# A change to a kernel

A Trainium2 kernel in raw Bass. Each change is traced through the code before it is run; then its result is given, and at the end why.

## The inputs

From the reference program:

~~~python
D_MODEL = 1024
BATCH = 1
SEQ = 512
DEPTH = 2
MEM_LEN = 256
D_FF = 2816
D_CONV = 512
CONV_WIDTH = 31
D_SGU = 512
SGU_GROUPS = 4
SGU_CHUNK = 128
SGU_GROUP_DIM = D_SGU // SGU_GROUPS
NSA_HEADS = 8
NSA_KV_GROUPS = 2
NSA_HEADS_PER_GROUP = NSA_HEADS // NSA_KV_GROUPS
NSA_HEAD_DIM = 64
CMP_LEN = 32
CMP_STRIDE = 16
SEL_BLOCK = 64
TOP_N = 16
WINDOW = 512
Q_BLOCK = 128
X_HEADS = 4
X_HEAD_DIM = 128
N_BRANCHES = 3
NEG_INF = -1e30
FORCE_SCORE = 1e4
EPS = 1e-6
COLS_CONV = 2 * D_CONV
COLS_SGU = 2 * D_SGU
COLS_Q = NSA_HEADS * NSA_HEAD_DIM
COLS_KV = 3 * 2 * NSA_KV_GROUPS * NSA_HEAD_DIM
COLS_NSA_GATE = NSA_HEADS * 3
COLS_MERGE = N_BRANCHES * D_MODEL
IN_COLS = COLS_CONV + COLS_SGU + COLS_Q + COLS_KV + COLS_NSA_GATE + COLS_MERGE
SPLITS = [COLS_CONV,
          COLS_CONV + COLS_SGU,
          COLS_CONV + COLS_SGU + COLS_Q,
          COLS_CONV + COLS_SGU + COLS_Q + COLS_KV,
          COLS_CONV + COLS_SGU + COLS_Q + COLS_KV + COLS_NSA_GATE]
~~~

The reference program's inputs, by name, type and shape:

~~~text
x: float32 [1, 512, 1024]
mem: float32 [1, 256, 1024]
norm_ffn1: float32 [2, 1024]
ffn1_wi: float32 [2, 1024, 5632]
ffn1_wo: float32 [2, 2816, 1024]
norm_mix: float32 [2, 1024]
w_in: float32 [2, 1024, 6424]
conv_w: float32 [2, 31, 512]
conv_b: float32 [2, 512]
conv_ln_g: float32 [2, 512]
conv_ln_b: float32 [2, 512]
conv_out: float32 [2, 512, 1024]
sgu_norm: float32 [2, 512]
sgu_ws: float32 [2, 4, 128, 128]
sgu_b: float32 [2, 4, 128]
sgu_out: float32 [2, 512, 1024]
nsa_q_norm: float32 [2, 64]
nsa_k_norm: float32 [2, 3, 64]
cmp_pe: float32 [2, 2, 32, 64]
cmp_w1: float32 [2, 2, 2048, 64]
cmp_w2: float32 [2, 2, 64, 64]
nsa_out: float32 [2, 512, 1024]
w_out: float32 [2, 1024, 1024]
norm_xattn: float32 [2, 1024]
mem_norm: float32 [2, 1024]
xq: float32 [2, 1024, 512]
xkv: float32 [2, 1024, 1024]
xq_norm: float32 [2, 128]
xk_norm: float32 [2, 128]
xo: float32 [2, 512, 1024]
norm_ffn2: float32 [2, 1024]
ffn2_wi: float32 [2, 1024, 5632]
ffn2_wo: float32 [2, 2816, 1024]
~~~

## The kernel

This version passes the check below. Parts that the changes do not touch are left out, as marked.

~~~python
from contextlib import ExitStack
import concourse.bass as bass
from concourse import mybir
F32 = mybir.dt.float32
F32R = mybir.dt.float32r
BF16 = mybir.dt.bfloat16
ALU = mybir.AluOpType
ACT = mybir.ActivationFunctionType
AX_X = mybir.AxisListType.X
P = 128
EPS = 1e-6
NEG = -1e30
def trunk(nc, x, mem, norm_ffn1, ffn1_wi, ffn1_wo, norm_mix, w_in, conv_w, conv_b, conv_ln_g,
# ... lines 14 to 16 left out
    _, T, D = x.shape
    L = norm_ffn1.shape[0]
    M = mem.shape[1]
    F = ffn1_wo.shape[1]
    CONV_W, DC = conv_w.shape[1:]
    GROUPS, CHUNK = sgu_b.shape[1:]
    DS = sgu_norm.shape[1]
    DH = nsa_q_norm.shape[1]
    XDH = xq_norm.shape[1]
    CMP_LEN = cmp_pe.shape[2]
    HEADS = nsa_out.shape[1] // DH
    KVG = 2
# ... lines 29 to 32 left out
    KD = D // P
    KB = DC // P
    TT = T // P
# ... lines 36 to 40 left out
    PAIRS = HEADS // KVG
# ... lines 42 to 47 left out
    U_CONV = U_KV + 6
    U_SGU = U_CONV + 6
    U_QP = U_SGU + 8
# ... lines 51 to 60 stand in the diff
    ctx = ExitStack()
    with ctx:
        def sb(name, shape, dt=F32):
            return ctx.enter_context(nc.sbuf_tensor(name, shape, dt))
        raw = sb("raw", [P, 2, KD, P])
        wH = sb("wH", [P, 4, KD, P], F32R)
        wL = sb("wL", [P, 4, KD, P], F32R)
        xT = sb("xT", [P, KD, T])
        gxH = sb("gxH", [P, KD, T], F32R)
        gxL = sb("gxL", [P, KD, T], F32R)
        hH = sb("hH", [P, 8, T], F32R)
        hL = sb("hL", [P, 8, T], F32R)
        big = sb("big", [P, 8 * T])
        convb = sb("convb", [P, 4 * (T + CONV_W - 1) + 4 * T])
        qT = sb("qT", [P, 4, T])
        kT = sb("kT", [P, 2, T])
        VW = DH + 1
        vtok = sb("vtok", [P, 4, 4 * VW])
        prob = sb("prob", [P, 6 * T])
        pc = sb("pc", [P, 2, KVG, TT, 32])
# ... lines 81 to 89 stand in the diff
        sq = sb("sq", [P, 2, T])
        tb = sb("tb", [P, 2, T])
        tab = sb("tab", [P, T])
        wsT = sb("wsT", [P, 4, P])
        wsn = sb("wsn", [P, 4, P])
        bbc = sb("bbc", [P, 4, P])
        ident = sb("ident", [P, P])
        ones = sb("ones", [P, P])
# ... lines 98 to 101 left out
        eps = sb("eps", [P, 1])
        w2 = sb("w2", [P, 2, DH])
# ... lines 104 to 117 stand in the diff
        NP_ROWS = 126
        NPAR = NP_ROWS + 4 * CONV_W
# ... lines 120 to 129 left out
        vG = big[:, 4 * T:8 * T].rearrange("p (j t) -> p j t", j=4)
        mrg = big[:, :].rearrange("p (j t) -> p j t", j=8)
# ... lines 132 to 144 stand in the diff
        def xnorm_tile(h, gx, k):
            return (gx if k < 4 else h)[:, k, :]
        ctab = convb[:, 0:4 * P].rearrange("p (a c) -> p a c", a=4)
        G_F1, G_MIX, G_X, G_MEM, G_F2 = 0, 8, 16, 24, 32
        P_CB, P_LG, P_LB, P_SG = 40, 44, 48, 52
        P_XQ, P_XK, P_NQ, P_NK, P_PE, P_CW = 56, 57, 58, 59, 62, NP_ROWS
        def col(c, rows=slice(0, P)):
            return par[rows, c:c + 1]
# ... lines 153 to 159 stand in the diff
        def pair_col(s):
            return s // TT, COLS[s % TT]
        def probs(s):
            w = T if s % 2 == 0 else T // 2
            at = 0 if s % 2 == 0 else 4 * T
# ... lines 165 to 171 left out
        order, seq = [], []
# ... lines 173 to 194 left out
        def gate_unit(n):
            return U_G + (n if n < 2 else 2 * n - 1)
        def branch_unit_of(n):
            return U_G + (2 * n + 2 if n < 23 else 47)
# ... lines 199 to 211 stand in the diff
            return ctx.enter_context(nc.semaphore(name))
        def risen(s, layer, n):
            per_layer, lead = rises[s.name]
            return layer * per_layer + (lead + n)
        landed = [sig(f"landed{i}", 32 * (U // 2)) for i in range(2)]
        split_h = sig("split_h", U)
        split_l = sig("split_l", U, 2)
        unit_mm = sig("unit_mm", U, 4)
        evac = sig("evac", U, 4)
        gx_h = sig("gx_h", 4 * KD)
        gx_l = sig("gx_l", 4 * KD)
# ... lines 223 to 230 stand in the diff
        small = sig("small", 16 * 10)
        memld = sig("memld", 16 * 1)
# ... lines 233 to 275 left out
        mem_sc = sig("mem_sc", 1)
        mem_tr = sig("mem_tr", 4)
        mem_h = sig("mem_h", 4)
# ... lines 279 to 291 stand in the diff
        xk_ok = sig("xk_ok", 2)
# ... lines 293 to 306 left out
        def _(sp):
# ... lines 308 to 330 left out
            def unit(l, u, i, src, kt=KD):
                s = u % 2
                sp.wait_ge(split_l, risen(split_l, l, u - 1 + 4 * i))
                half = kt // 2
                for h in (1, 0):
                    sp.dma_start(raw[:, s, h * half:(h + 1) * half, :], src(h, half))\
                        .then_inc(landed[s], 16)
# ... lines 338 to 373 left out
            with sp.Fori(0, L) as l:
# ... lines 375 to 412 left out
                for n in range(24):
# ... lines 414 to 416 left out
                    else:
                        sp.wait_ge(split_l, risen(split_l, l, u - 1))
# ... lines 419 to 425 left out
                    if n == 18:
# ... lines 427 to 434 stand in the diff
                ffn(l, U_F2, wi2, wo2)
# ... lines 436 to 440 left out
        def _(pool):
# ... lines 442 to 474 left out
            pool.sem_inc(split_l, risen(split_l, 0, 0))
            def low(l, s, i=0):
                n = rows_of(s)
                pool.wait_ge(split_h, risen(split_h, l, s + 1 + 4 * i))
                pool.tensor_tensor(wL[:, s % 4, 0:n, :], raw[:, s % 2, 0:n, :],
                                   wH[:, s % 4, 0:n, :].bitcast(F32), ALU.subtract)\
                                       .then_inc(split_l, 1)
            def lows(l, first, last):
                with pool.Fori(0, (last - first) // 4) as i:
                    for s in range(4):
                        low(l, first + s, i)
            with pool.Fori(0, L) as l:
# ... lines 487 to 493 stand in the diff
                            break
                        w = col(P_CW + CT * CONV_W + k)
                        if k == 0:
                            pool.tensor_scalar(o, cin[:, CT, 0:T], w, col(P_CB + CT), ALU.mult,
                                               ALU.add)
                        else:
                            pool.tensor_scalar(term, cin[:, CT, k:k + T], w, 0.0, ALU.mult,
                                               ALU.add)
                            pool.drain()
                            pool.tensor_tensor(o, o, term, ALU.add)
                        pool.drain()
                        k += 1
# ... lines 506 to 512 stand in the diff
        @block.tensor
        def _(pe):
            mm = pe.matmul
            def unit(l, u, i, kt, rh, rl, n=T, before=None, between=None):
                s = u % 4
                pe.wait_ge(split_l, risen(split_l, l, u + 1 + 4 * i))
                pe.wait_ge(evac, risen(evac, l, u - 3 + 4 * i))
# ... lines 520 to 534 left out
            def stat(l, s, weights, n=T):
                pe.wait_ge(stat_in, risen(stat_in, l, s + 1 if s < 5 else s))
                mm(pO[:, 0:n], weights[:, :], sacc[:, 0:n], start=True, stop=True)\
                    .then_inc(stat_mm, 1)
            gH, gL = (lambda k: gxH[:, k, :]), (lambda k: gxL[:, k, :])
            def norm_ready(l, n):
                def before(k):
                    pe.wait_ge(gx_l, risen(gx_l, l, KD * n + k + 1))
                return before
# ... lines 544 to 565 left out
            def turn(dst, src, k=P):
                return pe.transpose(dst, src, ident[0:k, 0:k])
# ... lines 568 to 583 left out
            with pe.Fori(0, L) as l:
# ... lines 585 to 748 left out
                    def ready(k):
                        if br == "C":
                            pe.wait_ge(c_l, risen(c_l, l, k + 1))
                        else:
                            pe.wait_ge(br_l, risen(br_l, l, (0 if br == "B" else 4) + k + 1))
# ... lines 754 to 789 left out
                def every(step, piece):
                    done = [0]
                    def between():
                        done[0] += 1
                        if done[0] % step == 0:
                            piece(done[0] // step - 1)
                    return between
                between = every(4, opening)
# ... lines 798 to 801 left out
                for i in range(1, NS + 1):
                    between = every(2, lambda p: attention(i, p))
                    branch(i - 1, between)
                    gate(i + 1, between)
                for n in range(NS, 24):
# ... lines 807 to 917 stand in the diff
                    n = 2 * a + hf
                    if n >= 4:
                        pe.wait_ge(fin_cp, n - 3)
                    for k in range(4):
                        last = turn(pg[:, n % 4, k * P:(k + 1) * P],
# ... lines 923 to 925 left out
        def _(act):
            made = [0]
            def copy(o, i, **kw):
                return act.activation(o, i, ACT.Copy, **kw)
            def split(l, u, i=0):
                s, n = u % 2, rows_of(u)
                act.wait_ge(landed[s], risen(landed[s], l, 32 * (u // 2 + 1) + 64 * i))
                act.wait_ge(unit_mm, risen(unit_mm, l, u - 3 + 4 * i))
                copy(wH[:, u % 4, 0:n, :], raw[:, s, 0:n, :]).then_inc(split_h, 1)
            def ahead(l, u, i=0):
                if u + 3 < U:
                    assert made[0] == u + 3
                    made[0] += 1
                    split(l, u + 3, i)
            def gx_tile(k):
                return gxH[:, k, :]
            def norm(l, n, gain, dst, u0):
                def high(k):
                    act.wait_ge(evac, risen(evac, l, 0 if u0 is None else u0 + k + 1))
                    copy(dst(k), xT[:, k, :], scale=col(gain + k)).then_inc(gx_h, 1)
                def square(k):
                    act.wait_ge(sq_used, risen(sq_used, l, KD * n + k - 1))
                    act.activation(sq[:, k % 2, :], xT[:, k, :], ACT.Square).then_inc(sq_done, 1)
                if u0 is None:
                    for k in range(KD):
                        high(k)
                for k in range(KD):
                    if u0 is not None:
                        ahead(l, u0 + k)
# ... lines 955 to 961 stand in the diff
                for ch, n in enumerate(CH):
                    start = made[0]
                    with act.Fori(0, n // 2) as i:
                        for c in range(2):
                            ahead(l, u + 2 * c, i)
                            act.wait_ge(evac, risen(evac, l, u + 2 * c + 1 + 4 * i))
                            act.activation(sil, tb[:, 0, :], ACT.Silu).then_inc(silu, 1)
                            ahead(l, u + 2 * c + 1, i)
                            act.wait_ge(evac, risen(evac, l, u + 2 * c + 2 + 4 * i))
# ... lines 971 to 981 left out
            with act.Fori(0, L) as l:
# ... lines 983 to 1102 left out
                for i in range(1, NS + 1):
# ... lines 1104 to 1138 left out
                    if i == 7:
# ... lines 1140 to 1144 left out
                        for k in range(KB):
                            copy(hH[:, BR["A"] + k, :], cacc[:, k, :]).then_inc(br_h, 1)
                def merged_high(m):
                    if m == 4:
                        act.wait_ge(unit_mm, risen(unit_mm, l, gate_unit(23) + 1))
                    act.wait_ge(m_in, risen(m_in, l, m + 1))
                    copy(merged_tile(hH, gxH, m), mrg[:, m, :]).then_inc(m_h, 1)
                for m in range(8):
                    if m == 0:
                        pair_high(3)
                    ahead(l, branch_unit_of(NS + m))
                    if NS + 1 + m < 24:
                        merge_gate(NS + 1 + m)
                    if 1 <= m <= 4:
# ... lines 1159 to 1165 stand in the diff
                                           memn[:, a, :], ACT.Square, accum_out=mst[:, a:a + 1])
# ... lines 1167 to 1211 stand in the diff
            TTt, TS, STT = dve.tensor_tensor, dve.tensor_scalar, dve.scalar_tensor_tensor
            def ready(l, u, i=0):
                dve.wait_ge(unit_mm, risen(unit_mm, l, u + 1 + 4 * i))
                return pg[:, u % 4, :]
            def scaled(dst, l, u, by=None):
                bank = ready(l, u)
                return TTt(dst, bank, rstd[:, :] if by is None else by, ALU.mult).then_inc(evac, 1)
# ... lines 1219 to 1225 stand in the diff
                def low(k):
                    dve.wait_ge(gx_h, risen(gx_h, l, KD * n + k + 1))
                    STT(dL(k), xT[:, k, :], col(gain + k), dH(k).bitcast(F32),
                        ALU.mult, ALU.subtract).then_inc(gx_l, 1)
                def add(k):
# ... lines 1231 to 1233 left out
                    if k == 0:
                        dve.tensor_copy(sacc[:, :], sq[:, 0, :]).then_inc(sq_used, 1)
                    else:
                        TTt(sacc[:, :], sacc[:, :], sq[:, k % 2, :], ALU.add).then_inc(sq_used, 1)
# ... lines 1238 to 1257 left out
            def residual(l, u, by):
                def update(k):
                    bank = ready(l, u + k)
                    STT(xT[:, k, :], bank, by, xT[:, k, :], ALU.mult, ALU.add).then_inc(evac, 1)
                return update
# ... lines 1263 to 1289 left out
            for k in range(KD):
                dve.wait_ge(pro_tr, k + 1)
                dve.tensor_copy(xT[:, k, :], pg[:, k % 4, :]).then_inc(pro_cp, 1)
            dve.wait_ge(pro_tr, KD + 1)
            for l in range(L):
                dve.tensor_copy(pall[:, l, 0:NP_ROWS], pT[:, l * P:l * P + NP_ROWS])
# ... lines 1296 to 1307 stand in the diff
                               float(DH) ** -0.5 / slope[j + 4 * e])
            dve.drain().then_inc(evac, risen(evac, 0, 0))
            dve.sem_inc(sq_used, risen(sq_used, 0, 0))
            with dve.Fori(0, L) as l:
                dve.tensor_copy(par[:, :], pall[:, bass.ds(l, 1), :]
# ... lines 1313 to 1319 stand in the diff
                root_of(l, 1, rstd)
                scaled(kvc[:, 0, :], l, U_KV)
                scaled(kvc[:, 1, :], l, U_KV + 1)
# ... lines 1323 to 1332 left out
                def squares(src, n=T):
                    dve.drain()
                    TTt(sacc[:, 0:n], src, src, ALU.mult)
                    stat_given(None)
                def normed(l, s, x_, g, n=T):
                    root_of(l, s, rv, n)
                    return STT(x_, x_, g, rv[:, 0:n], ALU.mult, ALU.mult)
# ... lines 1340 to 1599 left out
                def merged_low(m):
                    dve.wait_ge(m_h, risen(m_h, l, m + 1))
                    TTt(merged_tile(hL, gxL, m), mrg[:, m, :],
                        merged_tile(hH, gxH, m).bitcast(F32), ALU.subtract).then_inc(m_l, 1)
                def memory_low(i):
                    bank = pA[:, i, :]
                    dve.wait_ge(mem_h, risen(mem_h, l, i + 1))
                    for k in range(2):
                        kk = 2 * i + k
                        last = STT(memL[:, kk, :], bank[:, k * M:(k + 1) * M], col(G_MEM + kk),
                                   memH[:, kk, :].bitcast(F32), ALU.mult, ALU.subtract)
                    last.then_inc(mem_l, 1)
                pair_low(3)
                for m in range(8):
                    if NS + 1 + m < 24:
                        gate(NS + 1 + m)
                    branch(NS + m)
# ... lines 1617 to 1692 stand in the diff
                a, hf = divmod(n, 2)
                dve.wait_ge(fin_tr, n + 1)
                dve.tensor_copy(xnat[:, a, hf * T:(hf + 1) * T], pg[:, n % 4, :])\
# ... lines 1696 to 1717 left out
~~~

## The check

Each version is built for the chip and then run in the instruction-level simulator with its race detector on. The run must end, and the outputs must be finite and agree with the reference within bounds. A version can fail by a data race, a semaphore race, a deadlock, NaN or inf, wrong values, a read of memory that it has not written, or a refusal by the build. The simulator fills memory that was never written with NaN and refuses most reads of bytes that still belong to an earlier tile.

## Change 1, to the kernel above

~~~diff
--- before.py
+++ after.py
@@ -51,10 +51,10 @@
     U_NG = U_QP + 4
     U_CONV2 = U_NG + 2
     U_G = U_CONV2 + 2
-    U_WO = U_G + 48
+    U_XKV = U_G + 48
+    U_WO = U_XKV + 8
     U_XQ = U_WO + 8
-    U_XKV = U_XQ + 4
-    U_XO = U_XKV + 8
+    U_XO = U_XQ + 4
     U_F2 = U_XO + 8
     U = U_F2 + FFN
     assert U % 4 == 0
@@ -81,9 +81,11 @@
         att = prob[:, 0:4 * T].rearrange("p (a b t) -> p a b t", a=2, b=2)
         kvc = att[:, 1, :, :]
         tmp3 = sb("tmp3", [P, 3, T])
-        nmx = sb("nmx", [P, TT, 3 * HEADS])
-        nmHL = sb("nmHL", [P, T], F32R)
-        nmH, nmL = nmHL[0:3 * HEADS, :], nmHL[32:32 + 3 * HEADS, :]
+        xnm = sb("xnm", [P, 4, TT])
+        xvar = sb("xvar", [P, TT])
+        xsc = sb("xsc", [P, 4, TT])
+        xb = sb("xb", [P, 4, TT])
+        xden = sb("xden", [P, 2, TT])
         rstd = sb("rstd", [P, T])
         rv = sb("rv", [P, T])
         sacc = sb("sacc", [P, T])
@@ -104,14 +106,12 @@
         hc = sb("hc", [P, 2, 32])
         kcn = sb("kcn", [P, P])
         vcs = sb("vcs", [32, KVG, VW])
-        identR = sb("identR", [P, 3 * HEADS], F32R)
         gates = sb("gates", [P, TT, 3 * HEADS])
         nb = sb("nb", [P, 2, 2, KVG])
         dn = sb("dn", [P, 2, 2, KVG])
         wv = sb("wv", [P, 2, 2, KVG])
         nbc = sb("nbc", [P, KVG, TT])
         wc = sb("wc", [P, KVG, TT])
-        ow = sb("ow", [P, 2, 6])
         g8 = sb("g8", [P, PAIRS + 1])
         islope = sb("islope", [P, PAIRS])
         mst = sb("mst", [P, 2])
@@ -132,13 +132,14 @@
         xnat = big[:, :].rearrange("p (a d) -> p a d", a=TT)
         sil, sr, hb = tmp3[:, 0, :], tmp3[:, 1, :], tmp3[:, 2, :]
         memn = att[:, :, :, :].rearrange("p a b t -> p (a b t)").rearrange("p (a d) -> p a d", a=2)
-        memH = hH[:, 0:4, :].rearrange("p a t -> p (a t)").rearrange("p (k m) -> p k m", k=KD)
-        memL = hL[:, 0:4, :].rearrange("p a t -> p (a t)").rearrange("p (k m) -> p k m", k=KD)
+        memH = gxH[:, 0:4, :].rearrange("p a t -> p (a t)").rearrange("p (k m) -> p k m", k=KD)
+        memL = gxL[:, 0:4, :].rearrange("p a t -> p (a t)").rearrange("p (k m) -> p k m", k=KD)
         kx = kT[:, :, :].rearrange("p a t -> p (a t)").rearrange("p (h m) -> p h m", h=4)
-        vx = vtok[:, :, :].rearrange("p a b -> p (a b)")[:, 0:8 * (XDH + 1)]\
+        vx = vtok[:, :, :].rearrange("p a b -> p (a b)")[:, 0:8 * XDH]\
             .rearrange("p (a h c) -> p a h c", a=2, h=4)
+        xP = prob[:, 0:4 * T].rearrange("p (i c m) -> p i c m", i=2, c=TT)
+        xpt = prob[:, 4 * T:6 * T].rearrange("p (a t) -> p a t", a=2)
         vt = vtok[:, :, :].rearrange("p a (g c) -> p a g c", g=4)
-        o8 = wsT
         pt = sq
         def merged_tile(h, gx, k):
             return (h if k < 4 else gx)[:, k, :]
@@ -153,7 +154,7 @@
         pg = ctx.enter_context(nc.psum_tensor("pg", [P, 4, T], F32))
         pA = ctx.enter_context(nc.psum_tensor("pA", [P, 4, T], F32))
         pS, pT, pO = pA[:, 0:2, :], pA[:, 2, :], pA[:, 3, :]
-        NSTAT = 20
+        NSTAT = 16
         COLS = (3, 0, 2, 1)
         NS = PAIRS * TT
         RING = 2
@@ -199,13 +200,14 @@
         def rows_of(u):
             if U_NG <= u < U_CONV2 or U_XO <= u < U_F2:
                 return 4
-            if U_G <= u < U_WO and u in [branch_unit_of(n) for n in range(24)]:
+            if U_G <= u < U_XKV and u in [branch_unit_of(n) for n in range(24)]:
                 return 4
             return KD
-        order = ["nm"]
-        for h in range(4):
-            order += [(h, 0), (h, 1)] + ([("turn", h - 2)] if h >= 2 else [])
-        XSTEP = {key: n for n, key in enumerate(order + [("turn", 2), ("turn", 3)])}
+        XSTEP = {key: n for n, key in enumerate(
+            [("z", 0), ("z", 1), (0, 0), (0, 1), ("z", 2), (1, 0), (1, 1), ("z", 3),
+             (2, 0), (2, 1), (3, 0), (3, 1)])}
+        def mm_index(n):
+            return n if n < 10 else {12: 10, 13: 11, 15: 12}[n]
         rises = {}
         def sig(name, per_layer, lead=0):
             rises[name] = (per_layer, lead)
@@ -223,8 +225,8 @@
         sq_done = sig("sq_done", 4 * KD)
         sq_used = sig("sq_used", 4 * KD, 2)
         stat_in = sig("stat_in", NSTAT - 1)
-        stat_mm = sig("stat_mm", NSTAT - 2)
-        stat_rt = sig("stat_rt", NSTAT - 2)
+        stat_mm = sig("stat_mm", 13)
+        stat_rt = sig("stat_rt", 13)
         silu = sig("silu", 2 * FT)
         hid_h = sig("hid_h", 2 * FT)
         hid_l = sig("hid_l", 2 * FT)
@@ -279,13 +281,16 @@
         mem_l = sig("mem_l", 4)
         xv_tr = sig("xv_tr", 2)
         xv_cp = sig("xv_cp", 2)
-        xs_mm = sig("xs_mm", 8)
-        xs_out = sig("xs_out", 8)
-        xnm_l = sig("xnm_l", 1)
+        x_sq = sig("x_sq", 4)
+        xs_mm = sig("xs_mm", 4)
         xst_mm = sig("xst_mm", len(XSTEP))
         xst_out = sig("xst_out", len(XSTEP))
+        x_rt = sig("x_rt", 4)
+        x_b = sig("x_b", 4)
+        x_exp = sig("x_exp", 4)
+        x_p = sig("x_p", 4)
         xpv = sig("xpv", 4)
-        xo_out = sig("xo_out", 4)
+        xo_h = sig("xo_h", 4)
         xo_l = sig("xo_l", 4)
         par_in = sig("par_in", 1)
         q_ok = sig("q_ok", PAIRS)
@@ -427,8 +432,8 @@
                         sp.wait_ge(st_mm, risen(st_mm, l, NSTEP))
                         sp.dma_start(memn, mem[0].rearrange("(a p) d -> p a d", p=P))\
                             .then_inc(memld, 16)
-                for u0, w, n, kt in ((U_WO, w_out[l], 8, KD), (U_XQ, xq[l], 4, KD),
-                                     (U_XKV, xkv[l], 8, KD), (U_XO, xo[l], 8, 4)):
+                for u0, w, n, kt in ((U_XKV, xkv[l], 8, KD), (U_WO, w_out[l], 8, KD),
+                                     (U_XQ, xq[l], 4, KD), (U_XO, xo[l], 8, 4)):
                     with sp.Fori(0, n // 4) as i:
                         for c in range(4):
                             unit(l, u0 + c, i, at_col(w, i * (4 * P) + c * P), kt)
@@ -487,7 +492,7 @@
                 lows(l, 0, U_SGU)
                 pool.wait_ge(cin_in, risen(cin_in, l, 1))
                 k, o, term = 0, cacc[:, CT, :], wsn[:, :, :].rearrange("p g t -> p (g t)")
-                for u in range(U_SGU, U_WO):
+                for u in range(U_SGU, U_XKV):
                     low(l, u)
                     for _ in range(1 if u < U_CONV2 else 2):
                         if k == CONV_W:
@@ -506,7 +511,7 @@
                         if k == CONV_W:
                             pool.drain().then_inc(conv_in, 1)
                 assert k == CONV_W
-                lows(l, U_WO, U_XO)
+                lows(l, U_XKV, U_XO)
                 for u in range(U_XO, U_F2):
                     low(l, u)
                 lows(l, U_F2, U)
@@ -807,111 +812,132 @@
                     branch(n)
                     if n + 2 < 24:
                         gate(n + 2)
+                    if n == 21:
+                        pe.wait_ge(mem_sc, risen(mem_sc, l, 1))
+                        for i in range(4):
+                            for k in range(2):
+                                for a in range(2):
+                                    at = (2 * k + a) * P
+                                    kk = 2 * i + k
+                                    last = turn(pA[:, i, at:at + P],
+                                                memn[:, a, kk * P:(kk + 1) * P])
+                            last.then_inc(mem_tr, 1)
+                def mem_ready(k):
+                    pe.wait_ge(mem_l, risen(mem_l, l, k // 2 + 1))
+                def xv_turned(i):
+                    pe.wait_ge(evac, risen(evac, l, U_XKV + 6 + 2 * i))
+                    if i == 1:
+                        pe.wait_ge(xv_cp, risen(xv_cp, l, 1))
+                    for a in range(2):
+                        for hh in range(2):
+                            last = turn(pT[:, (2 * a + hh) * P:(2 * a + hh + 1) * P],
+                                        tb[:, i, hh * M + a * P:hh * M + (a + 1) * P])
+                    last.then_inc(xv_tr, 1)
+                for h in range(8):
+                    unit(l, U_XKV + h, 0, KD, lambda k: memH[:, k, :], lambda k: memL[:, k, :], n=M,
+                         before=mem_ready if h == 0 else None)
+                    if h == 3:
+                        stat(l, 12, ones)
+                    if h == 6:
+                        xv_turned(0)
+                    if h == 7:
+                        stat(l, 13, ones)
                 def m_ready(k):
                     pe.wait_ge(m_l, risen(m_l, l, k + 1))
                 for m in range(8):
                     unit(l, U_WO + m, 0, KD, lambda k: merged_tile(hH, gxH, k),
                          lambda k: merged_tile(hL, gxL, k), before=m_ready if m == 0 else None)
-                pe.wait_ge(mem_sc, risen(mem_sc, l, 1))
-                for i in range(4):
-                    for k in range(2):
-                        for a in range(2):
-                            at = (2 * k + a) * P
-                            kk = 2 * i + k
-                            last = turn(pA[:, i, at:at + P], memn[:, a, kk * P:(kk + 1) * P])
-                    last.then_inc(mem_tr, 1)
+                    if m == 0:
+                        xv_turned(1)
+                def x_bank(key):
+                    n = XSTEP[key]
+                    if n:
+                        pe.wait_ge(xst_out, risen(xst_out, l, n))
+                    else:
+                        pe.wait_ge(xv_cp, risen(xv_cp, l, 2))
+                    return pT
+                def x_norms(h):
+                    bank = x_bank(("z", h))
+                    if h == 0:
+                        pe.wait_ge(stat_in, risen(stat_in, l, 14))
+                        for c in range(TT):
+                            mm(bank[:, c:c + 1], sacc[:, c * P:(c + 1) * P], ones[:, 0:1],
+                               start=True, stop=True)
+                    pe.wait_ge(x_sq, risen(x_sq, l, h + 1))
+                    for c in range(TT):
+                        last = mm(bank[:, 4 + c:5 + c], sq[:, h % 2, c * P:(c + 1) * P],
+                                  ones[:, 0:1], start=True, stop=True)
+                    last.then_inc(xst_mm, 1)
+                def x_scores(h):
+                    if h:
+                        pe.wait_ge(x_exp, risen(x_exp, l, h))
+                    else:
+                        pe.wait_ge(xk_ok, risen(xk_ok, l, 2))
+                    pe.wait_ge(evac, risen(evac, l, U_XQ + h + 1))
+                    for c in range(TT):
+                        last = mm(pS[:, c // 2, c % 2 * M:(c % 2 + 1) * M],
+                                  qT[:, h, c * P:(c + 1) * P], kx[:, h, :], start=True, stop=True)
+                    last.then_inc(xs_mm, 1)
+                def x_turned(h, a):
+                    bank = x_bank((h, a))
+                    pe.wait_ge(x_p, risen(x_p, l, h + 1))
+                    for c in range(TT):
+                        last = turn(bank[:, c * P:(c + 1) * P],
+                                    xP[:, h % 2, c, a * P:(a + 1) * P])
+                    last.then_inc(xst_mm, 1)
+                def x_values(h):
+                    if h:
+                        pe.wait_ge(xo_l, risen(xo_l, l, h))
+                    for a in range(2):
+                        pe.wait_ge(xst_out, risen(xst_out, l, XSTEP[h, a] + 1))
+                        last = mm(pO, vx[:, a, h, :], xpt[:, a, :], start=(a == 0), stop=(a == 1))
+                    last.then_inc(xpv, 1)
+                def beside_queries(j, p):
+                    if j >= 1:
+                        if p == 2:
+                            x_norms(j - 1)
+                        if p == 3:
+                            x_scores(j - 1)
+                    if j >= 2:
+                        if p == 4:
+                            x_turned(j - 2, 0)
+                        if p == 5:
+                            x_turned(j - 2, 1)
+                        if p == 7:
+                            x_values(j - 2)
                 for j in range(4):
                     unit(l, U_XQ + j, 0, KD, lambda k: xnorm_tile(hH, gxH, k),
                          lambda k: xnorm_tile(hL, gxL, k),
-                         before=norm_ready(l, 2) if j == 0 else None)
-                    if j == 1:
-                        pe.wait_ge(mem_l, risen(mem_l, l, 4))
-                    if j >= 1:
-                        stat(l, 11 + j, ones)
-                def x_scores(h):
-                    for half in range(2):
-                        n = 2 * h + half
-                        if n >= 2:
-                            pe.wait_ge(xs_out, risen(xs_out, l, n - 1))
-                        for c in range(2):
-                            at = (2 * half + c) * P
-                            last = mm(pS[:, half, c * M:(c + 1) * M], qT[:, h, at:at + P],
-                                      kx[:, h, :], start=True, stop=True)
-                        last.then_inc(xs_mm, 1)
-                def mem_ready(k):
-                    pe.wait_ge(mem_l, risen(mem_l, l, k // 2 + 1))
-                XSTAT = {1: 15, 2: 16, 3: 17, 5: 18}
-                for h in range(8):
-                    unit(l, U_XKV + h, 0, KD, lambda k: memH[:, k, :], lambda k: memL[:, k, :], n=M,
-                         before=mem_ready if h == 0 else None)
-                    if h in XSTAT:
-                        stat(l, XSTAT[h], ones)
-                    if h >= 6:
-                        i = h - 6
-                        pe.wait_ge(xk_ok, risen(xk_ok, l, i + 1))
-                        if i == 0:
-                            pe.wait_ge(mem_l, risen(mem_l, l, 4))
-                        x_scores(2 * i)
-                        x_scores(2 * i + 1)
-                        pe.wait_ge(evac, risen(evac, l, U_XKV + 6 + 2 * i))
-                        if i == 1:
-                            pe.wait_ge(xv_cp, risen(xv_cp, l, 1))
-                        for a in range(2):
-                            for hh in range(2):
-                                last = turn(pT[:, (2 * a + hh) * P:(2 * a + hh + 1) * P],
-                                            tb[:, i, hh * M + a * P:hh * M + (a + 1) * P])
-                        last.then_inc(xv_tr, 1)
-                def all_of(c, m):
-                    one = identR[:, c:c + 1]
-                    return bass.AP(tensor=one.tensor, offset=one.offset, ap=[one.ap[0], [0, m]])
-                def x_free(key):
-                    n = XSTEP[key]
-                    if n >= 2:
-                        pe.wait_ge(xst_out, risen(xst_out, l, n - 1))
-                    return pA[:, n % 2, :]
-                def x_values(h):
-                    pe.wait_ge(xst_out, risen(xst_out, l, XSTEP[h, 1] + 1))
-                    if h >= 1:
-                        pe.wait_ge(xo_out, risen(xo_out, l, h))
-                    for c in range(TT):
-                        at = c % 2 * (XDH + 1)
-                        for a in range(2):
-                            p0 = (h % 2 * 2 + a) * T + c * P
-                            last = mm(pA[:, 2 + c // 2, at:at + XDH + 1], prob[:, p0:p0 + P],
-                                      vx[:, a, h, :], start=(a == 0), stop=(a == 1))
-                    last.then_inc(xpv, 1)
-                def x_turned(h):
-                    pe.wait_ge(xo_out, risen(xo_out, l, h + 1))
-                    bank = x_free(("turn", h))
-                    for c in range(TT):
-                        last = turn(bank[:, c * P:(c + 1) * P], o8[:, c, :])
-                    last.then_inc(xst_mm, 1)
-                pe.wait_ge(xs_out, risen(xs_out, l, 8))
-                bank = x_free("nm")
-                for c in range(TT):
-                    last = turn(bank[0:3 * HEADS, c * P:(c + 1) * P], nmx[:, c, :])
-                last.then_inc(xst_mm, 1)
-                pe.wait_ge(xv_cp, risen(xv_cp, l, 2))
-                pe.wait_ge(xnm_l, risen(xnm_l, l, 1))
-                for h in range(4):
-                    for a in range(2):
-                        bank = x_free((h, a))
-                        mm(bank, all_of(h, P), nmHL[:, :], start=True, stop=False)
-                        mm(bank, kx[:, h, a * P:(a + 1) * P], qT[:, h, :], start=False,
-                           stop=True).then_inc(xst_mm, 1)
-                    if h >= 2:
-                        x_turned(h - 2)
-                    if h >= 1:
-                        x_values(h - 1)
-                x_turned(2)
+                         before=norm_ready(l, 2) if j == 0 else None,
+                         between=every(3, lambda p: beside_queries(j, p)))
+                def xo_part(k):
+                    pe.wait_ge(xo_l, risen(xo_l, l, k + 1))
+                    for m in range(4):
+                        s = (U_XO + m) % 4
+                        if k == 0:
+                            pe.wait_ge(split_l, risen(split_l, l, U_XO + m + 1))
+                            pe.wait_ge(evac, risen(evac, l, U_XO + m - 3))
+                        mm(pg[:, s, :], wH[:, s, k, :], hH[:, k, :], start=(k == 0), stop=False)
+                        mm(pg[:, s, :], wH[:, s, k, :], hL[:, k, :], start=False, stop=False)
+                        last = mm(pg[:, s, :], wL[:, s, k, :], hH[:, k, :], start=False,
+                                  stop=(k == 3))
+                        if k == 3:
+                            last.then_inc(unit_mm, 1)
+                x_norms(3)
+                x_scores(3)
+                xo_part(0)
+                x_turned(2, 0)
+                x_turned(2, 1)
+                xo_part(1)
+                x_values(2)
+                x_turned(3, 0)
+                x_turned(3, 1)
+                xo_part(2)
                 x_values(3)
-                x_turned(3)
-                def xo_ready(k):
-                    pe.wait_ge(xo_l, risen(xo_l, l, k + 1))
-                for m in range(8):
-                    unit(l, U_XO + m, 0, 4, lambda k: hH[:, k, :], lambda k: hL[:, k, :],
-                         before=xo_ready if m == 0 else None)
-                ffn(l, U_F2, 1, 3, 19)
+                xo_part(3)
+                for m in range(4, 8):
+                    unit(l, U_XO + m, 0, 4, lambda k: hH[:, k, :], lambda k: hL[:, k, :])
+                ffn(l, U_F2, 1, 3, 15)
             pe.wait_ge(evac, risen(evac, L, 0))
             for a in range(TT):
                 for hf in range(2):
@@ -955,7 +981,7 @@
                         high(k)
                     square(k)
             def root(l, s, dst, scale, n=T):
-                act.wait_ge(stat_mm, risen(stat_mm, l, s + 1 if s < 10 else s - 1))
+                act.wait_ge(stat_mm, risen(stat_mm, l, mm_index(s) + 1))
                 act.activation(dst[:, 0:n], pO[:, 0:n], ACT.Sqrt, bias=eps[:, 0:1],
                                scale=scale).then_inc(stat_rt, 1)
             def ffn(l, u, last_norm):
@@ -1159,7 +1185,7 @@
                         merged_high(m - 1)
                     if NS + 2 + m < 24:
                         ahead(l, gate_unit(NS + 2 + m))
-                    if m == 5:
+                    if m == 3:
                         act.wait_ge(memld, risen(memld, l, 16))
                         for a in range(2):
                             act.activation(sq[:, :, :].rearrange("p a t -> p (a t)"),
@@ -1167,45 +1193,82 @@
                             act.drain()
                         act.activation(mst[:, :], mst[:, :], ACT.Sqrt, bias=eps[:, 0:1],
                                        scale=1.0 / D).then_inc(mem_st, 1)
-                for m in range(4, 8):
+                    if m == 6:
+                        act.wait_ge(unit_mm, risen(unit_mm, l, gate_unit(23) + 1))
+                        for i in range(4):
+                            act.wait_ge(mem_tr, risen(mem_tr, l, i + 1))
+                            for k in range(2):
+                                kk = 2 * i + k
+                                last = copy(memH[:, kk, :], pA[:, i, k * M:(k + 1) * M],
+                                            scale=col(G_MEM + kk))
+                            last.then_inc(mem_h, 1)
+                for m in range(4, 6):
                     merged_high(m)
-                norm(l, 2, G_X, lambda k: xnorm_tile(hH, gxH, k), U_WO)
-                for i in range(4):
-                    act.wait_ge(mem_tr, risen(mem_tr, l, i + 1))
-                    for k in range(2):
-                        kk = 2 * i + k
-                        last = copy(memH[:, kk, :], pA[:, i, k * M:(k + 1) * M],
-                                    scale=col(G_MEM + kk))
-                    last.then_inc(mem_h, 1)
-                for j in range(4):
-                    ahead(l, U_XQ + j)
-                    if j >= 1:
-                        root(l, 11 + j, rstd if j == 1 else rv, 1.0 / (D if j == 1 else XDH))
                 for h in range(8):
                     ahead(l, U_XKV + h)
-                    if h in (1, 2, 3, 5):
-                        root(l, {1: 15, 2: 16, 3: 17, 5: 18}[h], rv, 1.0 / XDH)
-                def x_taken(key):
-                    act.wait_ge(xst_mm, risen(xst_mm, l, XSTEP[key] + 1))
-                    return pA[:, XSTEP[key] % 2, :]
-                def x_out(h):
-                    bank = x_taken(("turn", h))
-                    copy(qT[:, h, :], bank)
-                    copy(hH[:, h, :], bank).then_inc(xst_out, 1)
-                copy(nmH[:, :], x_taken("nm")[0:3 * HEADS, :]).then_inc(xst_out, 1)
-                for h in range(4):
+                    if h == 1:
+                        merged_high(6)
+                        merged_high(7)
+                    if h == 3:
+                        root(l, 12, rv, 1.0 / XDH)
+                    if h == 7:
+                        root(l, 13, rv, 1.0 / XDH)
+                norm(l, 2, G_X, lambda k: xnorm_tile(hH, gxH, k), U_WO)
+                def x_square(h):
+                    act.wait_ge(evac, risen(evac, l, U_XQ + h + 1))
                     if h >= 2:
-                        act.wait_ge(xpv, risen(xpv, l, h - 1))
-                    for a in range(2):
-                        p0 = (h % 2 * 2 + a) * T
-                        act.activation(prob[:, p0:p0 + T], x_taken((h, a)), ACT.Exp)\
-                            .then_inc(xst_out, 1)
+                        act.wait_ge(xst_mm, risen(xst_mm, l, XSTEP["z", h - 2] + 1))
+                    act.activation(sq[:, h % 2, :], qT[:, h, :], ACT.Square).then_inc(x_sq, 1)
+                def x_root(h):
+                    act.wait_ge(xst_out, risen(xst_out, l, XSTEP["z", h] + 1))
+                    act.activation(xsc[:, h, :], xsc[:, h, :], ACT.Sqrt).then_inc(x_rt, 1)
+                def x_exps(h):
+                    act.wait_ge(x_b, risen(x_b, l, h + 1))
                     if h >= 2:
-                        x_out(h - 2)
-                x_out(2)
-                x_out(3)
+                        act.wait_ge(xst_mm, risen(xst_mm, l, XSTEP[h - 2, 1] + 1))
+                    for c in range(TT):
+                        act.activation(xP[:, h % 2, c, :], pS[:, c // 2, c % 2 * M:(c % 2 + 1) * M],
+                                       ACT.Exp, bias=xb[:, h, c:c + 1], scale=xsc[:, h, c:c + 1],
+                                       accum_out=xden[:, h % 2, c:c + 1])
+                    act.drain().then_inc(x_exp, 1)
+                def x_turned_out(h, a):
+                    act.wait_ge(xst_mm, risen(xst_mm, l, XSTEP[h, a] + 1))
+                    if h:
+                        act.wait_ge(xpv, risen(xpv, l, h))
+                    copy(xpt[:, a, :], pT).then_inc(xst_out, 1)
+                def x_high(h):
+                    act.wait_ge(xpv, risen(xpv, l, h + 1))
+                    copy(hH[:, h, :], pO).then_inc(xo_h, 1)
+                ahead(l, U_XQ)
+                x_square(0)
+                ahead(l, U_XQ + 1)
+                x_root(0)
+                x_square(1)
+                x_exps(0)
+                ahead(l, U_XQ + 2)
+                x_root(1)
+                x_turned_out(0, 0)
+                x_turned_out(0, 1)
+                x_square(2)
+                x_exps(1)
+                x_high(0)
+                ahead(l, U_XQ + 3)
+                x_root(2)
+                x_turned_out(1, 0)
+                x_turned_out(1, 1)
+                x_square(3)
+                x_exps(2)
+                x_high(1)
+                x_root(3)
+                x_turned_out(2, 0)
+                x_turned_out(2, 1)
+                x_exps(3)
+                x_high(2)
+                x_turned_out(3, 0)
+                x_turned_out(3, 1)
+                x_high(3)
                 norm(l, 3, G_F2, gx_tile, U_XO)
-                root(l, 19, rstd, 1.0 / D)
+                root(l, 15, rstd, 1.0 / D)
                 ffn(l, U_F2, None)
         @block.vector
         def _(dve):
@@ -1219,7 +1282,7 @@
             def stat_given(s):
                 dve.drain().then_inc(stat_in, 1)
             def root_of(l, s, dst, n=T):
-                dve.wait_ge(stat_rt, risen(stat_rt, l, s + 1 if s < 10 else s - 1))
+                dve.wait_ge(stat_rt, risen(stat_rt, l, mm_index(s) + 1))
                 dve.reciprocal(dst[:, 0:n], dst[:, 0:n])
                 dve.drain()
             def norm(l, n, dH, dL, gain, update):
@@ -1296,12 +1359,6 @@
                 dve.tensor_copy(pall[:, l, NP_ROWS:NPAR],
                                 pT[:, (2 + l) * P:(2 + l) * P + 4 * CONV_W])
             dve.wait_ge(consts, 1)
-            dve.memset(nmx[:, :, :], 0.0)
-            dve.tensor_copy(nmHL[:, :], sacc[:, :])
-            dve.tensor_copy(identR[:, :], sacc[:, 0:3 * HEADS])
-            dve.drain()
-            for r in (0, 32):
-                dve.tensor_copy(identR[r:r + 3 * HEADS, :], ident[r:r + 3 * HEADS, r:r + 3 * HEADS])
             for j in range(PAIRS):
                 for e in range(KVG):
                     dve.memset(islope[e * DH:(e + 1) * DH, j:j + 1],
@@ -1313,7 +1370,8 @@
                                 .rearrange("p a c -> p (a c)")).then_inc(par_in, 1)
                 dve.drain()
                 TS(g8[:, 0:PAIRS], islope[:, :], col(P_NQ), None, ALU.mult)
-                TS(g8[:, PAIRS:PAIRS + 1], col(P_XQ), float(XDH) ** -0.5, None, ALU.mult)
+                TS(g8[:, PAIRS:PAIRS + 1], col(P_XQ), col(P_XK), float(XDH) ** -0.5, ALU.mult,
+                   ALU.mult)
                 norm(l, 0, gx_high, gx_low, G_F1, None)
                 root_of(l, 0, rstd)
                 ffn(l, 0, 0, (1, gx_high, gx_low, G_MIX))
@@ -1617,76 +1675,96 @@
                     if m == 4:
                         for k in range(4):
                             merged_low(k)
-                    if m == 6:
+                    if m == 4:
                         dve.wait_ge(mem_st, risen(mem_st, l, 1))
                         dve.reciprocal(mst[:, :], mst[:, :])
                         dve.drain()
                         for a in range(2):
                             last = TS(memn[:, a, :], memn[:, a, :], mst[:, a:a + 1], None, ALU.mult)
                         last.then_inc(mem_sc, 1)
+                for i in range(4):
+                    memory_low(i)
                 for m in range(4, 8):
                     merged_low(m)
-                norm(l, 2, lambda k: xnorm_tile(hH, gxH, k), lambda k: xnorm_tile(hL, gxL, k), G_X,
-                     residual(l, U_WO, 1.0))
-                for i in range(4):
-                    memory_low(i)
-                root_of(l, 12, rstd)
-                for j in range(4):
-                    scaled(qT[:, j, :], l, U_XQ + j)
-                    if j:
-                        normed(l, 12 + j, qT[:, j - 1, :], g8[:, PAIRS:PAIRS + 1])
-                    squares(qT[:, j, :])
-                def x_max(h):
-                    for half in range(2):
-                        dve.wait_ge(xs_mm, risen(xs_mm, l, 2 * h + half + 1))
-                        dve.tensor_reduce(nmx[:, 2 * half:2 * half + 2, h],
-                                          pS[:, half, :].rearrange("p (c m) -> p c m", c=2),
-                                          AX_X, ALU.max, negate=True).then_inc(xs_out, 1)
                 for h in range(8):
                     bank = ready(l, U_XKV + h)
                     dst = kx[:, h, :] if h < 4 else tb[:, (h - 4) // 2,
                                                        ((h - 4) % 2) * M:((h - 4) % 2 + 1) * M]
                     dve.tensor_copy(dst, bank[:, 0:M]).then_inc(evac, 1)
                     if h == 1:
-                        normed(l, 16, qT[:, 3, :], g8[:, PAIRS:PAIRS + 1])
                         squares(kT[:, 0, :])
-                    if h in (3, 5):
-                        normed(l, 17 + (h == 5), kT[:, (h == 5) * 1, :], col(P_XK))
+                    if h == 5:
+                        normed(l, 12, kT[:, 0, :], g8[:, PAIRS:PAIRS + 1])
                         dve.drain().then_inc(xk_ok, 1)
-                    if h == 3:
                         squares(kT[:, 1, :])
-                    if h == 4:
-                        dve.memset(vx[:, :, :, XDH:XDH + 1], 1.0)
-                    if h >= 6:
-                        x_max(2 * (h - 6))
-                        x_max(2 * (h - 6) + 1)
-                        i = h - 6
-                        dve.wait_ge(xv_tr, risen(xv_tr, l, i + 1))
-                        dve.tensor_copy(vx[:, :, 2 * i:2 * i + 2, 0:XDH],
+                    if h == 6:
+                        dve.wait_ge(xv_tr, risen(xv_tr, l, 1))
+                        dve.tensor_copy(vx[:, :, 0:2, :],
                                         pT.rearrange("p (a h c) -> p a h c", a=2, h=2))\
                                             .then_inc(xv_cp, 1)
-                dve.wait_ge(xst_out, risen(xst_out, l, XSTEP["nm"] + 1))
-                TTt(nmL[:, :], pA[0:3 * HEADS, XSTEP["nm"] % 2, :], nmH[:, :].bitcast(F32),
-                    ALU.subtract).then_inc(xnm_l, 1)
+                normed(l, 13, kT[:, 1, :], g8[:, PAIRS:PAIRS + 1])
+                dve.drain().then_inc(xk_ok, 1)
+                dve.wait_ge(xv_tr, risen(xv_tr, l, 2))
+                dve.tensor_copy(vx[:, :, 2:4, :],
+                                pT.rearrange("p (a h c) -> p a h c", a=2, h=2)).then_inc(xv_cp, 1)
+                norm(l, 2, lambda k: xnorm_tile(hH, gxH, k), lambda k: xnorm_tile(hL, gxL, k), G_X,
+                     residual(l, U_WO, 1.0))
+                def x_query(h):
+                    bank = ready(l, U_XQ + h)
+                    dve.tensor_copy(qT[:, h, :], bank).then_inc(evac, 1)
+                def x_mean(h):
+                    dve.wait_ge(xst_mm, risen(xst_mm, l, XSTEP["z", h] + 1))
+                    if h == 0:
+                        TS(xvar[:, :], pT[:, 0:4], 1.0 / D, EPS, ALU.mult, ALU.add)
+                        dve.drain()
+                        TS(xvar[:, :], xvar[:, :], EPS, None, ALU.mult)
+                        dve.drain()
+                    STT(xsc[:, h, :], pT[:, 4:8], 1.0 / XDH, xvar[:, :], ALU.mult, ALU.add)\
+                        .then_inc(xst_out, 1)
+                def x_max(h):
+                    dve.wait_ge(xs_mm, risen(xs_mm, l, h + 1))
+                    for half in range(2):
+                        dve.tensor_reduce(xnm[:, h, 2 * half:2 * half + 2],
+                                          pS[:, half, :].rearrange("p (c m) -> p c m", c=2),
+                                          AX_X, ALU.max, negate=True)
+                    dve.wait_ge(x_rt, risen(x_rt, l, h + 1))
+                    dve.reciprocal(xsc[:, h, :], xsc[:, h, :])
+                    dve.drain()
+                    TTt(xb[:, h, :], xnm[:, h, :], xsc[:, h, :], ALU.mult).then_inc(x_b, 1)
+                def x_weigh(h):
+                    d = xden[:, h % 2, :]
+                    dve.wait_ge(x_exp, risen(x_exp, l, h + 1))
+                    dve.reciprocal(d, d)
+                    dve.drain()
+                    for c in range(TT):
+                        t = xP[:, h % 2, c, :]
+                        last = TS(t, t, d[:, c:c + 1], None, ALU.mult)
+                    last.then_inc(x_p, 1)
                 def x_low(h):
-                    dve.wait_ge(xst_out, risen(xst_out, l, XSTEP["turn", h] + 1))
-                    TTt(hL[:, h, :], qT[:, h, :], hH[:, h, :].bitcast(F32), ALU.subtract)\
-                        .then_inc(xo_l, 1)
-                for h in range(4):
-                    dve.wait_ge(xpv, risen(xpv, l, h + 1))
-                    banks = pA[:, 2:4, 0:2 * (XDH + 1)].rearrange("p a (m c) -> p a m c", m=2)
-                    w = ow[:, :, 0:2]
-                    dve.reciprocal(w, banks[:, :, :, XDH])
-                    dve.drain()
-                    w = bass.AP(tensor=w.tensor, offset=w.offset,
-                                ap=[w.ap[0], [6, 2], [1, 2], [0, XDH]])
-                    TTt(o8[:, :, :].rearrange("p (a m) c -> p a m c", a=2),
-                        banks[:, :, :, 0:XDH], w, ALU.mult).then_inc(xo_out, 1)
-                    if h >= 1:
-                        x_low(h - 1)
+                    dve.wait_ge(xo_h, risen(xo_h, l, h + 1))
+                    TTt(hL[:, h, :], pO, hH[:, h, :].bitcast(F32), ALU.subtract).then_inc(xo_l, 1)
+                x_query(0)
+                x_mean(0)
+                x_max(0)
+                x_query(1)
+                x_weigh(0)
+                x_mean(1)
+                x_max(1)
+                x_query(2)
+                x_weigh(1)
+                x_low(0)
+                x_mean(2)
+                x_max(2)
+                x_query(3)
+                x_weigh(2)
+                x_low(1)
+                x_mean(3)
+                x_max(3)
+                x_weigh(3)
+                x_low(2)
                 x_low(3)
                 norm(l, 3, gx_high, gx_low, G_F2, residual(l, U_XO, 1.0))
-                root_of(l, 19, rstd)
+                root_of(l, 15, rstd)
                 ffn(l, U_F2, 1, None)
                 dve.drain()
             for n in range(2 * TT):
~~~

### Trace

1. The hunks, in order:
 - Unit order becomes U_XKV (8), U_WO (8), U_XQ (4), U_XO (8). The total U is unchanged.
 - nmx, nmHL, identR and ow go. xnm, xvar, xsc, xb and xden come in, all small.
 - memH/memL move to gxH/gxL[0:4]. vx drops its ones column. xP = prob[0:4T] and xpt = prob[4T:6T].
 - NSTAT becomes 16, with mm_index for stat_mm/stat_rt (13 rises). XSTEP has 12 entries.
 - New semaphores are x_sq, x_rt, x_b, x_exp, x_p and xo_h. xs_mm becomes 4.
 - SP load order and the Pool `lows` ranges follow the new unit order.
 - PE: memory transposes move to n == 21, then XKV, WO, XQ with cross attention in `between`, then `xo_part` over four open banks pg[0..3].
 - ACT: memory statistics at m == 3, memH at m == 6, and a hand-written interleaving of `ahead` and the x_* steps.
 - DVE: the matching interleaving, and g8 gets both gains.

2. Unit arithmetic. 8+8+4+8 matches the old 8+4+8+8, so `assert U % 4 == 0` holds. `lows(l, U_XKV, U_XO)` covers 20 units, 5 trips of 4. The SP groups of 8, 8, 4, 8 divide by 4. This closes.

3. Does memH in gxH[0:4] overwrite live gate input? ACT writes it after `unit_mm ... gate_unit(23) + 1`, the last gate. PE order is branch(21), gate(23), then the transposes, so mem_tr can be reached. Merged tiles occupy hH[0:4] and gxH[4:8], so they are disjoint. The norm 2 high parts go to gxH[0:4] after evac of WO unit 0, whose matmuls follow XKV on PE. MATMULs complete in program order by the Trainium skill's TensorE page. Closed.

4. Bounds of vx: 8*128 = 1024 floats, while vtok holds 4*4*65 = 1040. The DVE copies write all four heads (xv_cp 1, then 2), and x_bank(("z",0)) waits xv_cp 2. Closed.

5. Statistics counts. mm_index gives 0..9, then 12→10, 13→11, 15→12, which is 13 rises and equals the constant. stat_in: k squares give 12 and 13, norm 2 gives 14, norm 3 gives 15 = NSTAT-1. `x_norms(0)` waits for 14. Closed.

6. Arithmetic of the scores. xvar = EPS*(sum/D+EPS), and xsc = mean(q²)+xvar, then root and reciprocal. This equals normalising q after the missing rstd. The gain g_q*g_k*XDH^-0.5 is applied to k. The bias is -max*xsc. Values agree with the old formula.

7. Is xst_out, raised by both DVE (z) and ACT (turned), a semaphore race? PE issues steps 0..11 in the order z0, z1, (0,0), (0,1), z2, (1,0), (1,1), z3, and so on, and each waits for the previous out. The rises form one chain, so it is ordered.

8. The pipeline for heads 0 and 1, with p running 0..7 if `between` is called 24 times per unit (those lines are left out). XQ+1: x_norms(0) needs x_sq 1, given after evac U_XQ+1. DVE x_mean(0) raises xst_out 1, ACT x_root(0) follows, and DVE x_max(0) raises x_b 1. XQ+2: x_norms(1), x_scores(1) (x_exp 1), x_turned(0,*) (x_p 1), x_values(0). XQ+3 does the same for heads 2, 2, 1, 1. ACT and DVE orders supply each of these. No cycle appears here.

9. Does the new `xo_part` have its weights? For k == 0 it runs m = 0..3 and each executes `pe.wait_ge(split_l, risen(split_l, l, U_XO + m + 1))`. At m = 3 the count is U_XO+4, meaning unit U_XO+3 must have its low part. Pool's `low` for it waits on split_h for that unit, which ACT raises in `split(l, U_XO+3)`.

10. Which ACT line issues that split? `ahead(l, u)` calls split(l, u+3). The printed sequence has ahead(U_XQ), +1, +2, +3, which split U_XQ+3, +4, +5, +6. Since U_XO = U_XQ+4, the last of these is U_XO+2. The next call is in `norm(l, 3, G_F2, gx_tile, U_XO)`: `ahead(l, u0 + k)` with k = 0, which splits U_XO+3. The line `assert made[0] == u + 3` confirms it: at that call made[0] must equal U_XO+3, so no earlier line can have split that unit.

11. Can ACT reach norm 3 while PE waits? After ahead(U_XQ+3), ACT runs x_root(2), x_turned_out(1,*), x_square(3), x_exps(2), x_high(1), x_root(3). It then reaches x_turned_out(2,0), which waits `xst_mm` for XSTEP[2,0]+1 = 9. PE raises the ninth in x_turned(2,0), which stands after `xo_part(0)` in PE program order. By then PE has raised only 8 (z3 last).

12. The cycle: PE in xo_part(0), m = 3, waits split_l for U_XO+3. Pool waits split_h for U_XO+3. ACT, whose split stands behind x_turned_out(2,0), waits xst_mm 9. PE owes that rise. The lead of 2 on split_l is already inside `risen`, and `sem_inc` supplied it once, so it hides no slack. Units m = 0..2 of xo_part(0) proceed: U_XO+2 was split and evac U_XO was raised by x_query(3). Only m = 3 stops.

13. Other new accesses, briefly. sq[h%2] is rewritten by x_square(2) only after xst_mm z0, and by norm 3 after the last turned step. pO is rewritten by x_values(h) after xo_l h. pS is rewritten after x_exp h, which follows the DVE max. xP[h%2] is rewritten after XSTEP[h-2,1]. These are ordered. The m == 3 square into sq depends partly on lines left out.

14. Weighing: no earlier race, unwritten read or build refusal follows from the printed lines. The cycle of step 12 depends on program order alone, occurs in layer 0 and holds on every schedule. The forecast is a hang at PE's wait for the fourth XO weight tile.

Verdict before the run: it deadlocks (chance of passing: 3 in 100).

### Result

The version deadlocked.

~~~text
DeadlockException: Deadlock detected!
simulate(): machine quiescent with 7 timeline(s) still parked — deadlock:
  Core 0: PE waits for PL, PL waits for ACT, ACT waits for PE.
  The program has branches, so an instruction said to be still to come may never run.
  Core 0: PE is stuck at I-7954 (EventSemaphore, just before kernel.py:920): split_l (Sem103) is 169 and must be >= 170. PL I-2288 (TensorTensor, kernel.py:484) adds 1 on each pass of its loop, and PL is stuck in that loop at I-2741; 83 more instructions would add to it.
  Core 0: PL is stuck at I-2741 (TensorTensor, kernel.py:484): split_h (Sem102) is 167 and must be >= 168. ACT I-9415 (Activation, kernel.py:955) adds 1 on each pass of its loop, and ACT is stuck in that loop at I-11582; 175 more instructions would add to it.
  Core 0: ACT is stuck at I-11582 (EventSemaphore, just before kernel.py:955): xst_mm (Sem169) is 8 and must be >= 9. PE I-7766 (Matmult, kernel.py:868) adds 1 on each pass of its loop, and PE is stuck in that loop at I-7954; 11 more instructions would add to it.
  Core 0: SP is stuck at I-14700 (FusedRegOps, just before kernel.py:341): split_l (Sem103) is 169 and must be >= 170. PL I-2288 (TensorTensor, kernel.py:484) adds 1 on each pass of its loop, and PL is stuck in that loop at I-2741; 83 more instructions would add to it.
  Core 0: DVE is stuck at I-14062 (Reciprocal, kernel.py:1737): x_exp (Sem173) is 3 and must be >= 4. ACT I-11513 (Drain, just before kernel.py:955) adds 1 on each pass of its loop, and ACT is stuck in that loop at I-11582; 3 more instructions would add to it.
~~~

## Trying a fix

Steps 9 to 12 found this fault: PE at split_l 169 of 170, PL at split_h 167 of 168, ACT at xst_mm 8 of 9. The split of U_XO+3 must precede x_turned_out(2, 0), and norm 3 must not issue it again.

~~~diff
--- before.py
+++ after.py
@@ -978,5 +978,6 @@
                 for k in range(KD):
                     if u0 is not None:
-                        ahead(l, u0 + k)
+                        if (n, k) != (3, 0):
+                            ahead(l, u0 + k)
                         high(k)
                     square(k)
@@ -1260,4 +1261,5 @@
                 x_exps(2)
                 x_high(1)
+                ahead(l, U_XO)
                 x_root(3)
                 x_turned_out(2, 0)
~~~

The early split needs unit_mm at U_XO, which x_square(3) already implies through evac, and a load whose split_l wait needs only unit U_XO+1. PE can then finish xo_part(0) and raise xst_mm 9. made still advances by one, so its assert holds. The later rises for heads 2 and 3 follow in order. The remaining risk is a race or wrong value in the tail or in layer 1 that the hang hid. Chance of passing: 84 in 100.

The patched version passed the check.

The run confirms the moved split and, with it, the counts and values of both layers in the simulator; the patched version was not run on a chip. The patch cures the fault, with no wait added to another engine, and keeps the whole change. It gives up only that `x_root(3)` now stands behind the split's waits for `landed` and `unit_mm`. Another place would be PE's stream: all the m = 3 parts, for k = 0 to 3, would have to stand after `x_values(3)`, since ACT's `x_high(3)` waits for that step before norm 3 issues the split, and the later parts read the same weight tile (not run).

## Why change 1 failed

A split that a consumer waits for must stand in ACT's stream before ACT's first wait for a rise that PE makes only after that consumer. The rule comes from the code, as in-order streams with a circular wait. The old kernel was safe because its first XO unit followed every cross-attention step on PE, so ACT could reach norm 3. A chip would hang too (not run).

The trace in hindsight. Steps 9 to 12 decided it, and the message confirms them. The 170 is U_XO+4 plus the lead of 2, and the required `split_h` is 168, so U_XO is 164 and the stop is in layer 0. Step 8 assumed the number of `between` calls from left-out lines. The message settles that the pipeline advanced, with DVE waiting for `x_exp` 4 at head 3. Step 13 leaves the square into `sq` at `m == 3` partly open; the patched version keeps those lines and passed the check.

To carry over. When a consumer is moved ahead of steps that its weight producer's engine must also pass, find which `ahead` call splits each needed unit, here u+3, and check that this call stands before that engine's first wait for a rise that the consumer's engine makes only after the moved consumer.
